# A change to a kernel

A Trainium2 kernel in raw Bass. Each change is traced through the code before it is run; then its result is given, and at the end why.

## The inputs

From the reference program:

~~~python
D_MODEL = 1024
BATCH = 1
SEQ = 256
DEPTH = 2
N_MIXERS = 2
N_SSM_LAYERS = (DEPTH + 1) // 2
N_ATTN_LAYERS = DEPTH // 2
RMS_EPS = 1e-6
SSM_GROUP = 16
SSM_GROUPS = D_MODEL // SSM_GROUP
SSM_STATE = 64
STEP_MIN = 1e-3
STEP_MAX = 1e-1
ATTN_HEAD_DIM = 64
ATTN_HEADS = D_MODEL // ATTN_HEAD_DIM
DILATED_GROUPS = ((128, 1), (512, 4), (2048, 16))
N_DIL_GROUPS = len(DILATED_GROUPS)
QKV_COLS = N_DIL_GROUPS * 3 * ATTN_HEADS * ATTN_HEAD_DIM
ATTN_BLOCK = 128
ROPE_THETA = 10000.0
PEER_HEADS = 8
PEER_N_KEYS = 128
PEER_N_EXPERTS = PEER_N_KEYS * PEER_N_KEYS
PEER_KEY_DIM = 256
PEER_HALF = PEER_KEY_DIM // 2
PEER_TOPK = 16
PEER_CHUNK = 128
kernel_name = "hybrid_s5_dilated_attn_peer"
_drawn_inputs = setup_inputs
def setup_inputs(seed: int = 0) -> dict:
    key = jax.random.key(seed)
    ks = jax.random.split(key, 20)
    f32 = jnp.float32
    nrm = jax.random.normal
    nA, nB = N_SSM_LAYERS, N_ATTN_LAYERS
    G, P, H = SSM_GROUPS, SSM_STATE, SSM_GROUP
    x = nrm(ks[0], (BATCH, SEQ, D_MODEL), f32)
    norm_mix = 1.0 + 0.02 * nrm(ks[1], (DEPTH, D_MODEL), f32)
    norm_ffn = 1.0 + 0.02 * nrm(ks[2], (DEPTH, D_MODEL), f32)
    norm_final = 1.0 + 0.02 * nrm(ks[3], (D_MODEL,), f32)
    s5_lam_re = -0.5 + 0.01 * nrm(ks[4], (nA, G, P), f32)
    s5_lam_im = jnp.pi * jnp.arange(P, dtype=f32) + 0.01 * nrm(ks[5], (nA, G, P), f32)
    s5_log_step = jax.random.uniform(ks[6], (nA, G), f32,
                                     minval=math.log(STEP_MIN), maxval=math.log(STEP_MAX))
    s5_b_re = nrm(ks[7], (nA, G, P, H), f32) * (2 * H) ** -0.5
    s5_b_im = nrm(ks[8], (nA, G, P, H), f32) * (2 * H) ** -0.5
    s5_c_re = nrm(ks[9], (nA, G, H, P), f32) * (2 * P) ** -0.5
    s5_c_im = nrm(ks[10], (nA, G, H, P), f32) * (2 * P) ** -0.5
    s5_d = nrm(ks[11], (nA, D_MODEL), f32)
    s5_w_glu = nrm(ks[12], (nA, D_MODEL, 2 * D_MODEL), f32) * D_MODEL ** -0.5
    attn_w_qkv = nrm(ks[13], (nB, D_MODEL, QKV_COLS), f32) * D_MODEL ** -0.5
    attn_w_o = nrm(ks[14], (nB, ATTN_HEADS * ATTN_HEAD_DIM, D_MODEL), f32) * (
        ATTN_HEADS * ATTN_HEAD_DIM) ** -0.5
    peer_w_q = nrm(ks[15], (DEPTH, D_MODEL, PEER_HEADS * PEER_KEY_DIM), f32) * D_MODEL ** -0.5
    peer_sub_keys = nrm(ks[16], (DEPTH, PEER_HEADS, 2, PEER_N_KEYS, PEER_HALF), f32) * PEER_HALF ** -0.5
    peer_u = nrm(ks[17], (DEPTH, PEER_N_EXPERTS, D_MODEL), f32) * D_MODEL ** -0.5
    peer_v = nrm(ks[18], (DEPTH, PEER_N_EXPERTS, D_MODEL), f32) * PEER_HEADS ** -0.5
    return {"x": x, "norm_mix": norm_mix, "norm_ffn": norm_ffn, "norm_final": norm_final,
            "s5_lam_re": s5_lam_re, "s5_lam_im": s5_lam_im, "s5_log_step": s5_log_step,
            "s5_b_re": s5_b_re, "s5_b_im": s5_b_im, "s5_c_re": s5_c_re, "s5_c_im": s5_c_im,
            "s5_d": s5_d, "s5_w_glu": s5_w_glu, "attn_w_qkv": attn_w_qkv, "attn_w_o": attn_w_o,
            "peer_w_q": peer_w_q, "peer_sub_keys": peer_sub_keys, "peer_u": peer_u,
            "peer_v": peer_v}
def setup_inputs(seed=0):
    import zlib
    import numpy as np
    out = dict(_drawn_inputs(seed))
    spreads = {}
    factors = {}
    for name, (base, spread) in spreads.items():
        noise = np.random.default_rng([zlib.crc32(name.encode()), seed]).standard_normal(out[name].shape)
        drawn = base * np.exp(spread * noise) if base else spread * noise
        out[name] = __import__('jax').numpy.asarray(drawn.astype(out[name].dtype))
    for name, factor in factors.items():
        out[name] = (out[name] * factor).astype(out[name].dtype)
    return out
~~~

## The kernel

This version passes the check below. Parts that the changes do not touch are left out, as marked.

~~~python
from collections import namedtuple
from contextlib import ExitStack
import numpy as np
import concourse.bass as bass
from concourse import mybir
F32 = mybir.dt.float32
U32 = mybir.dt.uint32
ALU = mybir.AluOpType
ACT = mybir.ActivationFunctionType
AX = mybir.AxisListType
P = 128
D = 1024
SEQ = 256
NC = SEQ // P
KT = D // P
# ... lines 16 to 22 left out
HEADS, DH = 16, 64
DILATED = ((128, 1), (512, 4), (2048, 16))
NG = len(DILATED)
PH, NKEYS, TOPK = 8, 128, 16
QUARTERS = 4
QH, QHP = PH // QUARTERS, 2 * PH // QUARTERS
# ... lines 29 to 33 left out
QUAD = 4
TG = P // QUAD
QUADS = STEPS // QUAD
QPQ = QUADS // QUARTERS
BLOCK = 512
# ... lines 39 to 52 left out
TopK = namedtuple("TopK", "stop itop itopf best pos posi posj posij posf gsum grec found gex S2 cand eq")
# ... lines 54 to 57 left out
def norm_event(layer, c, ffn):
    return 4 * layer + 2 * c + ffn
def build(nc, x, gains, lam, b_in, b_state, c_out, d_skip, w_glu, w_qkv, w_o, w_q, keys, experts, consts,
          masks, out):
    ctx = ExitStack()
    with ctx:
# ... lines 64 to 67 left out
        X = sb("X", [P, NC, D])
        H = sb("H", [P, D])
        Hrep = sb("Hrep", [P, QUAD, D])
        hT = sb("hT", [P, KT, P])
        gT = sb("gT", [P, KT, P])
        gains_at = [sb("gain_mix", [P, D]), sb("gain_ffn", [P, D])]
# ... lines 74 to 79 left out
        lay = sb("lay", [P, NC, 2, QUAD, QUADS])
# ... lines 81 to 86 left out
        S = sb("S", [P, 2, 2, TG])
        zs = sb("zs", [P, 5, PAIRS])
        conv = sb("conv", [P, KT, 32])
        stat = sb("stat", [P, 8])
# ... lines 91 to 96 left out
        ps = ctx.enter_context(nc.psum_tensor("ps", [P, 8, 512], F32))
# ... lines 98 to 131 left out
        sig = view(area, 12288, D)
        craw = view(ringmem, 0, 2, PAIRS, GH)
        small = view(ringmem, 1024, 28, PAIRS)
        tmpc = view(ringmem, 2048, 4, PAIRS, GH)
        BS = wt[:, 0, 0:4, :].rearrange("p k n -> p (k n)").rearrange(
            "p (i w c) -> p i w c", i=PAIRS, w=2)
        wq_ring = [view(ringmem, 4096 * i, KT, BLOCK) for i in (2, 3)]
        wglu = [wt[:, 1]] + [view(ringmem, 4096 * i, KT, BLOCK) for i in (1, 2, 3)]
        (lre, lim, step, xr, sn, cs, lr, li, lm1, dn, rdn, ta, tb, tc, td, cre, cim, cre2, cim2, absf,
# ... lines 141 to 146 stand in the diff
        def top_k_places(small, big):
            best, pos, posi, posj = [view(small, 192 + 32 * i, QH, TOPK) for i in range(4)]
            return TopK(stop=view(small, 0, QHP, TOPK), itop=view(small, 64, QHP, TOPK).bitcast(U32),
                        itopf=view(small, 128, QHP, TOPK), best=best, pos=pos.bitcast(U32),
                        posi=posi.bitcast(U32), posj=posj.bitcast(U32),
                        posij=view(small, 256, 2, QSTEPS).bitcast(U32),
                        posf=view(small, 320, 2 * QSTEPS), gsum=view(small, 416, QH),
                        grec=view(small, 418, QH), found=view(small, 420, 2, QSTEPS),
                        gex=view(small, 384, QH, TOPK), S2=view(big, 0, QHP, NKEYS),
# ... lines 156 to 168 left out
        QT = view(area, 9216, NG, 4, P)
# ... lines 170 to 183 left out
        h_half = sem("h_half")
# ... lines 185 to 191 left out
        gain_in = [sem("gain_mix_in"), sem("gain_ffn_in")]
# ... lines 193 to 196 left out
        glu_used = sem("glu_used")
        wq_in = [sem(f"wq_in{i}") for i in range(2)]
        wq_used = sem("wq_used")
# ... lines 200 to 203 left out
        root_ready = sem("root_ready")
        normed = sem("normed")
        turned = sem("turned")
# ... lines 207 to 241 left out
        glu_done = sem("glu_done")
# ... lines 243 to 247 left out
        gate_exp = sem("gate_exp")
# ... lines 249 to 252 left out
        hrep_ready = sem("hrep_ready")
# ... lines 254 to 280 left out
        class Gather:
            def __init__(self, slot):
                self.slot, self.done = slot, 0
            def at(self, phase, n):
                if phase is None:
                    return
                end = STEPS * phase + 2 * min(n, PAIRS_G)
                while self.done < end:
                    self.slot(self.done)
                    self.done += 1
# ... lines 291 to 295 left out
        def event(ph, i, heads=(0, QH)):
            if ph == 0 and i == 0:
                return heads[1]
            last_phase = ph == 2 * NC - 1 and (i > 0 or heads[1] > 1)
            return QUARTERS * ph + i + 2 + last_phase
        FIRST = [(0, 0, (h, h + 1)) for h in range(QH)]
        LAST = [(2 * NC - 1, 0, (h, h + 1)) for h in range(QH)]
        BANKS0 = (5, 6, 7, 4)
# ... lines 304 to 323 left out
        def _(sp):
            def load_gain(n):
                which = n % 2
                sp.dma_start(gains_at[which][:, :],
                             gains[n:n + 1, :].to_broadcast([P, D])).then_inc(gain_in[which], 16)
# ... lines 329 to 332 left out
            sp.dma_start(X[:, 0, :], x[0:P, :]).then_inc(x_in[0], 16)
# ... lines 334 to 338 left out
            def weights(layer, c, first, last):
                for i in range(first, last):
                    n = item(layer, c, i)
                    if layer == 0:
                        src = w_glu[i] if i < WQ0 else w_q[0, i - WQ0]
                    elif i < WO:
                        src = w_qkv[i]
                    elif i < WQ1:
                        src = w_o[i - WO]
                    else:
                        src = w_q[1, i - WQ1]
# ... lines 350 to 355 left out
                    sp.dma_start(wt[:, n % 2].rearrange("p k n -> p (k n)"), src).then_inc(w_in[n % 2], 16)
            def next_gain(e, n):
                sp.wait_ge(normed, e + 1)
# ... lines 359 to 365 left out
            sp.dma_start(X[:, 1, :], x[P:2 * P, :]).then_inc(x_in[1], 16)
            weights(0, 0, 5, 6)
            sp.wait_ge(glu_used, 4)
            for i in range(2):
                sp.dma_start(wq_ring[i].rearrange("p k n -> p (k n)"), w_q[0, 2 + i]).then_inc(wq_in[i], 16)
            weights(0, 1, 0, 1)
            next_gain(norm_event(0, 1, 0), 2)
            sp.wait_ge(idx_ready, event(0, QUARTERS - 1))
            weights(0, 1, 1, 8)
            next_gain(norm_event(0, 1, 1), 3)
# ... lines 376 to 383 left out
            next_gain(norm_event(1, 1, 0), 4)
            for c in range(NC):
                sp.wait_ge(out_ready, c + 1)
                sp.dma_start(out[c * P:(c + 1) * P, :], H[:, :]).then_inc(out_done, 16)
            sp.wait_ge(out_done, 16 * NC)
        @block.tensor
        def _(pe):
            def slot(s):
# ... lines 392 to 395 left out
                n, j = divmod(at, QUAD)
# ... lines 397 to 404 left out
                                         start=(n == 0), stop=(n == QUADS - 1), skip_group_check=True)
                last.then_inc(v_pe, 1)
            g = Gather(slot)
            def spread_block(phase, u, bank, behind):
                j, half = divmod(u, 2)
                rows_j = slice(TG * j, TG * (j + 1))
                if behind is not None:
# ... lines 412 to 420 stand in the diff
                    if SPREAD_TO[u] == 4:
                        pe.wait_ge(best_ready, event(phase, 0))
                    spread_block(phase, u, SPREAD_TO[u], SPREAD_BEHIND[u])
            def phase_end(phase):
                g.at(phase, PAIRS_G - 2)
                spread_next(phase + 1, (4, 5))
                g.at(phase, PAIRS_G - 1)
                spread_next(phase + 1, (6,))
                g.at(phase, PAIRS_G)
                spread_next(phase + 1, (7,))
            def turn(src, event):
                pe.wait_ge(normed, event + 1)
                for k in range(KT):
                    last = pe.transpose(ps[:, 2 + k // 4, (k % 4) * P:(k % 4 + 1) * P],
                                        src[:, k * P:(k + 1) * P], ident)
# ... lines 436 to 447 stand in the diff
                last.then_inc(turned, 1)
            def project(n, bank, act):
                pe.wait_ge(w_in[n % 2], 16 * (n // 2 + 1))
                for k in range(KT):
                    last = pe.matmul(ps[:, bank, :], act[:, k, :], wt[:, n % 2, k, :], start=(k == 0),
                                     stop=(k == KT - 1))
                last.then_inc(w_used, 1)
            def project_turned(n, bank, second_half=None, parts=(0, 1, 2, 3), done=None, w=None,
                               opens=True, ends=True):
                if w is None:
                    pe.wait_ge(w_in[n % 2], 16 * (n // 2 + 1))
                    w = wt[:, n % 2]
                for k in range(KT):
                    if k == KT // 2 and second_half is not None:
                        pe.wait_ge(hT_ready, second_half + 1)
                    for m in parts:
                        last = pe.matmul(ps[:, bank, m * P:(m + 1) * P], w[:, k, m * P:(m + 1) * P],
                                         hT[:, k, :], start=(opens and k == 0 and m == parts[0]),
                                         stop=(k == KT - 1), skip_group_check=True)
                if ends:
                    last.then_inc(done or w_used, 1)
            def peer_scores(gphase, layer, c, at_norm, at_wq):
                e, ph = norm_event(layer, c, 1), NC * layer + c
                g.at(gphase, at_norm + 2)
                turn(H, e)
# ... lines 473 to 475 left out
                for i in range(QUARTERS + 1):
# ... lines 477 to 481 left out
                    if i < QUARTERS:
                        project_turned(item(layer, c, (WQ0, WQ1)[layer] + i), 4 + i)
# ... lines 484 to 487 left out
            def last_first_scores(gphase, ph, e, at_wq):
# ... lines 489 to 491 left out
                project_turned(n, 4, parts=(0, 1), done=first_q)
# ... lines 493 to 496 left out
                project_turned(n, 5, parts=(2, 3))
# ... lines 498 to 500 left out
            def score_quarter(ph, i, heads=(0, QH)):
                pe.wait_ge(q_copied, event(ph, i, heads))
                bank = 4 + i + (heads == (1, 2))
                for m in range(2 * heads[0], 2 * heads[1]):
# ... lines 505 to 508 left out
            def last_scores():
                for i in range(1, QUARTERS):
                    n = item(1, NC - 1, WQ1 + i)
                    for half in range(2):
# ... lines 513 to 515 left out
                        project_turned(n, 4 + i, parts=(2 * half, 2 * half + 1), opens=(half == 0),
# ... lines 517 to 532 left out
            def s5_bu(c, m):
# ... lines 534 to 536 left out
                if m == ST // 2:
                    pe.wait_ge(hT_ready, norm_event(0, c, 0) + 1)
                for weights, half in ((WB, 1), (LB, 0)):
                    if c == 0 and half == 0:
                        pe.wait_ge(lb_ready, m + 1)
                    for i in range(2):
                        for r in range(2):
                            for q in range(PPT):
                                quad, at = slice(32 * q, 32 * (q + 1)), r * P + i * HALF
                                last = pe.matmul(ps[:, 4 + q, at:at + HALF],
                                                 weights[quad, 2 * m + i, r, :],
                                                 hT[quad, 2 * m + i, half * HALF:(half + 1) * HALF],
# ... lines 549 to 564 left out
            def s5_y(c, k):
# ... lines 566 to 581 left out
                for q in range(PPT):
                    quad = slice(32 * q, 32 * (q + 1))
                    last = pe.matmul(ps[quad, 2, 0:HALF], conv[quad, k, :], hT[quad, k, 0:HALF],
# ... lines 585 to 610 left out
            def first_scores():
                e = norm_event(0, 0, 1)
                turn_halves(H, e, 1)
                pe.wait_ge(half_copied, 2)
                def score(count, bank, i, parts=(0, 1, 2, 3)):
                    pe.wait_ge(q_copied, count)
                    for m in parts:
                        last = pe.matmul(ps[:, bank, m * P:(m + 1) * P], qT[:, i % 2, m, :],
                                         keysT[:, QHP * i + m, :], start=True, stop=True,
                                         skip_group_check=True)
                    last.then_inc(score_done, 1)
                project_turned(item(0, 0, WQ0), 4, e, parts=(0, 1), done=first_q)
# ... lines 623 to 641 stand in the diff
                pe.wait_ge(lamT_ready, 1)
                lam_to_channels(0)
                lam_to_channels(1)
                turn_halves(H, norm_event(0, 0, 0), 0)
                pe.wait_ge(half_copied, 1)
                pe.wait_ge(wb_in, 16)
                s5_bu(0, 0)
# ... lines 649 to 653 left out
                pe.wait_ge(hT_ready, norm_event(0, 0, 0) + 1)
# ... lines 655 to 666 left out
                    if k == KT - 2:
                        pe.wait_ge(bu_used, ST)
                        for n in range(k - 1):
                            glu_rest(n)
                glu_first(KT - 2, KT + 1)
                for n in range(KT - 3, KT - 1):
                    glu_rest(n)
# ... lines 674 to 679 stand in the diff
                pe.wait_ge(best_ready, event(0, 1))
                pe.wait_ge(score_copied, 1)
                s5_bu(c, 0)
                open_y()
                for m in range(ST):
                    g.at(gphase, S5_AT[m] + (1 if m else 2))
                    if m + 1 < ST:
# ... lines 687 to 763 left out
            def layer1(gphase, c):
                e = norm_event(1, c, 0)
                g.at(gphase, 1)
                pe.wait_ge(hrep_ready, 2 * QUAD * (gphase + 1))
                turn(H, e)
                for half in range(2):
                    base = QKV_AT[half]
                    for j in range(11):
                        g.at(gphase, base + j)
                        n = 9 * (2 * c + half) + j
                        if j < 9:
# ... lines 775 to 782 left out
                            project(item(1, c, QKV + 9 * half + j), 2 + j % 2, hT)
# ... lines 784 to 824 left out
        def _(act):
            steps = [0]
            def link(ins):
                steps[0] += 1
                ins.then_inc(act_step, 1)
                act.wait_ge(act_step, steps[0])
            def slot(s):
# ... lines 832 to 835 left out
                n, j = divmod(at, QUAD)
# ... lines 837 to 842 left out
                for i in range(2):
                    last = act.activation(S[:, u % 2, i, :], own, ACT.Copy,
                                          scale=lay[:, phase % NC, 1, j - 1 + i, n:n + 1])
# ... lines 846 to 848 left out
                if beside_heads(phase, at // 2):
                    link(act.activation(tanhs[:, b, :], gelu_args[:, b, :], ACT.Tanh))
                    for i in range(2):
                        half = halves[:, b, i:i + 1]
                        last = act.activation(gelus[:, b, i:i + 1], tanhs[:, b, i:i + 1], ACT.Identity,
                                              bias=half, scale=half)
# ... lines 855 to 859 left out
                act.wait_ge(gelu_ready, u + 1)
                for i in range(2):
                    last = act.activation(S[:, u % 2, i, :], S[:, u % 2, i, :], ACT.Copy,
                                          scale=gelus[:, u % 2, i:i + 1])
                last.then_inc(s_ready, 1)
            g = Gather(slot)
            def copy_block(phase, u, bank):
# ... lines 867 to 874 stand in the diff
                    copy_block(phase, u, SPREAD_TO[u])
            def phase_end(phase):
                g.at(phase, PAIRS_G)
                act.wait_ge(dots_ready, PAIRS_G * (phase + 1))
                copy_next(phase + 1, (4, 5, 6))
                g.at(phase + 1, 1)
                copy_next(phase + 1, (7,))
            def root(e):
                act.wait_ge(var_ready, e + 1)
                act.activation(stat[:, 2:3], stat[:, 1:2], ACT.Sqrt).then_inc(root_ready, 1)
            def copy_turn(dst, src_ready, count, done):
                act.wait_ge(src_ready, count)
                act.copy(dst[:, :, :].rearrange("p k t -> p (k t)"), banks(2, 4)).then_inc(done, 1)
            def copy_half(half, event, use):
                if half == 0:
# ... lines 890 to 896 stand in the diff
                    last = act.copy(dst.rearrange("p k t -> p (k t)"), src)
                last.then_inc((half_copied, hT_ready)[half], 1)
            def by_parity(dst, src):
                return act.copy(dst.rearrange("p k (b a) -> p k b a", b=2),
                                src.rearrange("p (k a b) -> p k b a", a=HALF, b=2))
            def peer_scores(gphase, layer, c, at_norm, at_wq):
                e, ph = norm_event(layer, c, 1), NC * layer + c
# ... lines 904 to 906 left out
                copy_turn(hT, turned, e + 1, hT_ready)
# ... lines 908 to 916 left out
                gate_quarter(ph, 0)
            def last_first_gates(gphase, ph, at_wq):
# ... lines 919 to 927 left out
                for h in range(QH):
                    g.at(gphase, HEAD_GATE[h])
                    gate_quarter(*LAST[h])
            def copy_query(ph, i, n):
                act.wait_ge(w_used, n + 1)
                if i >= 2:
                    act.wait_ge(score_done, event(ph, i - 2))
                act.copy(qT[:, i % 2].rearrange("p k t -> p (k t)"),
                         ps[:, 4 + i, :]).then_inc(q_copied, 1)
# ... lines 937 to 944 stand in the diff
                n, at = QPQ * i + QPQ // QH * heads[0], TOPK * heads[0]
                act.wait_ge(sel_ready, e)
                for j in range(QUAD):
                    for r in range(QUAD):
                        last = act.copy(lay[TG * r:TG * (r + 1), ph % NC, :, j, n:n + width],
                                        sel[TG * j:TG * (j + 1), :, at + width * r:at + width * (r + 1)])
                    if e == 1:
                        link(last)
                        act.copy(rows[:, 0, j, 0:width],
                                 lay[:, 0, 0, j, 0:width]).then_inc((first_rows, idx_ready)[j == QUAD - 1], 1)
                if e == 1:
                    return
                link(last)
                act.copy(rows[:, ph % NC, :, n:n + width],
                         lay[:, ph % NC, 0, :, n:n + width]).then_inc(idx_ready, 1)
            def last_gates():
                ph = 2 * NC - 1
                for n in range(PAIRS_G):
                    g.at(ph, n)
                    for i in range(1, QUARTERS):
                        if n == LATE_AT[i][1] + 1:
                            copy_query(ph, i, item(1, NC - 1, WQ1 + i))
                        if n == LAST_PARTS[TOPK_PARTS * i + TOPK_PARTS - 1]:
                            gate_quarter(ph, i)
# ... lines 969 to 975 left out
            def table(m):
# ... lines 977 to 982 left out
                act.activation(cosT[:, q, :], cosT[:, q, :], ACT.Sin, bias=half_pi[:, 0:1], scale=-TWO_PI)
                act.activation(sinT[:, q, :], sinT[:, q, :], ACT.Sin, scale=TWO_PI).then_inc(tab_act, 1)
            def place_c(n):
                act.wait_ge(c_ready, n + 1)
                for a in range(2):
                    half = slice(STATE * a, STATE * (a + 1))
                    act.activation((CW, CL)[n // 2][half, :, n % 2, GH * a:GH * (a + 1)], tmpc[half, n],
                                   ACT.Copy, scale=(1.0, -1.0)[n % 2]).then_inc(cw_ready, 1)
            def base_y(c, k):
                act.activation(ps[:, 2, 0:P], hT[:, k, :], ACT.Copy,
                               scale=skip[:, k:k + 1]).then_inc(y_base, 1)
# ... lines 994 to 1011 left out
            def first_layer0():
# ... lines 1013 to 1034 left out
                for half in range(2):
                    act.wait_ge(glu_used, 2 * half + 1)
                    act.activation(sig[:, half * BLOCK:(half + 1) * BLOCK], ps[:, half, :],
                                   ACT.Sigmoid).then_inc(sig_ready, 1)
                e = norm_event(0, 0, 1)
                root(e)
                copy_half(0, e, 1)
                copy_half(1, e, 1)
                root(norm_event(0, 1, 0))
                def copy_q(i, bank, parts=slice(0, QHP)):
                    act.copy(qT[:, i % 2, parts].rearrange("p k t -> p (k t)"),
                             ps[:, bank, P * parts.start:P * parts.stop]).then_inc(q_copied, 1)
# ... lines 1047 to 1063 stand in the diff
                copy_q(1, BANKS0[1])
                for i in range(2):
                    last = act.copy(late_scores[i].rearrange("p a n -> p (a n)"), ps[:, BANKS0[2 + i], :])
                last.then_inc(score_copied, 1)
                g.at(0, PARTS0_AT[0])
                act.wait_ge(turned, norm_event(0, 1, 0) + 1)
                for half in range(2):
                    last = by_parity(hT[:, 4 * half:4 * half + 4, :], ps[:, 2 + half, :])
                last.then_inc(hT_ready, 1)
                g.at(0, PARTS0_AT[3])
                gate_quarter(0, 1, apart=(0, PARTS0_AT[3] + 1))
            def layer0(gphase, c):
                e = norm_event(0, c, 0)
                link(act.activation(MS[:, :, 0:1], ramp[:, 0:PPD].unsqueeze(2), ACT.Copy, scale=0.0))
# ... lines 1078 to 1081 left out
                for z in (P3, P4):
                    act.activation(z[:, :, 0:1], ramp[:, 0:PPD].unsqueeze(2), ACT.Copy, scale=0.0)
                open_states(0)
                base_y(c, 0)
                for n in range(S5_AT[0] + 1, S5_AT[ST] + 1):
                    g.at(gphase, n)
                    if n in PARTS0_AT[7::4]:
                        gate_quarter(0, PARTS0_AT.index(n) // TOPK_PARTS + 1, apart=(0, n + 1))
# ... lines 1090 to 1099 left out
                act.activation(sig, banks(6, 8), ACT.Sigmoid).then_inc(sig_ready, 1)
                peer_scores(gphase, 0, c, NORM1_AT, WQ_AT)
            def exp_p(c, half, h):
                u, n = HEADS * c + NH * half + h, NG * P * (c + 1)
                act.wait_ge(nmx_ready, u + 1)
                act.activation(SS[u % 2][:, 0:n], SS[u % 2][:, 0:n], ACT.Exp, bias=nmx[:, u:u + 1],
                               scale=DH ** -0.5, accum_out=den[:, u:u + 1]).then_inc(p_ready, 1)
# ... lines 1107 to 1112 left out
            def layer1(gphase, c):
                e = norm_event(1, c, 0)
                g.at(gphase, 2)
                copy_turn(hT, turned, e + 1, hT_ready)
                for half in range(2):
                    base = QKV_AT[half]
                    for j in range(9 + 3):
                        g.at(gphase, base + j)
                        if half == 0 and base + j in PARTS_AT[3::4]:
                            gate_quarter(c + 1, PARTS_AT.index(base + j) // TOPK_PARTS + 1,
                                         apart=(gphase, base + j + 1))
                        if j >= 1 and j <= 9 and (j - 1) % 3 == 2:
                            act.wait_ge(w_used, item(1, c, QKV + 9 * half + j))
                            gr = (j - 1) // 3
                            dst = V0[:, gr, half * BLOCK:(half + 1) * BLOCK] if c == 0 else V1[:, gr, :]
                            act.copy(dst, ps[:, 2 + (j - 1) % 2, :]).then_inc(acc_v, 1)
                        if j >= 3 and (j - 3) % 3 < 2:
# ... lines 1130 to 1132 left out
                            dst = (QT[:, gr] if k == 0 else
                                   K0[:, gr, 4 * half:4 * half + 4, :] if c == 0 else K1[:, gr])
                            act.copy(dst.rearrange("p m t -> p (m t)"), ps[:, 4 + m % 2, :]).then_inc(qk_copied, 1)
                    base = HEADS_AT + HALF_AT * half
                    if half == 0:
                        g.at(gphase, PARTS_AT[-1])
                        gate_quarter(c + 1, QUARTERS - 1, apart=(gphase, PARTS_AT[-1] + 1))
# ... lines 1140 to 1149 left out
            act.activation(step, small[:, 2, :], ACT.Exp).then_inc(lam_act, 1)
            act.wait_ge(lam_dve, 1)
            act.activation(mag1, xr, ACT.Exp)
            act.activation(mag, xr, ACT.Exp, scale=2.0).then_inc(lam_act, 1)
            act.wait_ge(lam_dve, 2)
            act.activation(sn, frac1, ACT.Sin, scale=TWO_PI).then_inc(lam_act, 1)
            act.wait_ge(zeroed, 6)
            link(act.activation(absf, frac1, ACT.Abs))
            act.activation(cs, absf, ACT.Sin, bias=half_pi[:, 0:1], scale=-TWO_PI).then_inc(lam_act, 1)
# ... lines 1159 to 1164 left out
            root(norm_event(1, 0, 0))
            layer1(1, 0)
            phase_end(1)
            root(norm_event(1, 1, 0))
# ... lines 1169 to 1174 left out
        def _(pool):
# ... lines 1176 to 1182 left out
            def link(ins):
                steps[0] += 1
                ins.then_inc(pool_step, 1)
                pool.wait_ge(pool_step, steps[0])
# ... lines 1187 to 1196 left out
            def c_plane(n):
# ... lines 1198 to 1200 left out
                first, second, op = ((re, im, ALU.subtract), (im, re, ALU.add))[n % 2]
# ... lines 1202 to 1221 left out
            for s in range(2 * NC * STEPS):
                phase, at = divmod(s, STEPS)
                n, j = divmod(at, QUAD)
                if s < QUAD - 1:
                    pool.wait_ge(first_rows, s + 1)
                if at % QSTEPS == (QUAD - 1 if s < QUAD else 0):
# ... lines 1228 to 1230 left out
                if s in (4, 6):
                    pool.wait_ge(wq_used, s // 2 - 1)
# ... lines 1233 to 1239 left out
        def _(v):
            steps = [0]
            def link(ins):
                steps[0] += 1
                ins.then_inc(dve, 1)
                v.wait_ge(dve, steps[0])
            def slot(s):
                u, second = divmod(s, 2)
                phase, at = divmod(s, STEPS)
                n, j = divmod(at, QUAD)
# ... lines 1250 to 1255 left out
                if n == 0:
                    v.wait_ge(hrep_ready, 2 * QUAD * phase + 2 * j + 2)
                v.wait_ge(landed[i], 16 * (s // RING + 1))
                last = v.tensor_tensor_reduce(ring[:, i, 0:D], ring[:, i, 0:D], hrep(phase, j),
                                              1.0, 0.0, ALU.mult, ALU.add, dots[:, b, second:second + 1])
                if not second:
                    return
                if beside_heads(phase, at // 2):
# ... lines 1264 to 1267 left out
                    link(v.tensor_scalar(arg, arg, GELU_X3, GELU_X, ALU.mult, ALU.add))
# ... lines 1269 to 1271 left out
            def peer_end(phase):
# ... lines 1273 to 1277 left out
                v.tensor_tensor(X[:, c, :], X[:, c, :], banks(0, 2), ALU.add).then_inc(peer_done, 1)
            def norm_sum(c):
                link(v.tensor_tensor_reduce(gflat, X[:, c, :], X[:, c, :], 1.0, 0.0, ALU.mult,
                                            ALU.add, stat[:, 0:1]))
                v.tensor_scalar(stat[:, 1:2], stat[:, 0:1], 1.0 / D, EPS, ALU.mult,
                                ALU.add).then_inc(var_ready, 1)
            def norm_scale(c, e, done, h_free, count):
                which = e % 2 if e < 8 else 0
                v.wait_ge(root_ready, e + 1)
                link(v.reciprocal(stat[:, 3:4], stat[:, 2:3]))
                v.wait_ge(gain_in[which], 16 * (min(e, 8) // 4 + 1))
                if count:
                    v.wait_ge(h_free, count)
                v.scalar_tensor_tensor(out=H[:, :], in0=X[:, c, :], scalar=stat[:, 3:4],
                                       in1=gains_at[which][:, :], op0=ALU.mult, op1=ALU.mult).then_inc(done, 1)
            def norm(gphase, start, c, e, done, h_free, count):
                norm_sum(c)
                g.at(gphase, start + 1)
                norm_scale(c, e, done, h_free, count)
            def norm_halves(c, e, between=None):
                link(v.tensor_tensor_reduce(gflat, X[:, c, :], X[:, c, :], 1.0, 0.0, ALU.mult,
                                            ALU.add, stat[:, 0:1]))
                v.tensor_scalar(stat[:, 1:2], stat[:, 0:1], 1.0 / D, EPS, ALU.mult,
                                ALU.add).then_inc(var_ready, 1)
                if between is not None:
                    between()
                v.wait_ge(root_ready, e + 1)
                link(v.reciprocal(stat[:, 3:4], stat[:, 2:3]))
                v.wait_ge(gain_in[e % 2], 16)
                for half in range(2):
                    cols = slice(half * 512, (half + 1) * 512)
                    v.scalar_tensor_tensor(out=H[:, cols], in0=X[:, c, cols], scalar=stat[:, 3:4],
                                           in1=gains_at[e % 2][:, cols], op0=ALU.mult,
                                           op1=ALU.mult).then_inc((h_half, normed)[half], 1)
            def s5_lambda():
# ... lines 1313 to 1318 left out
                link(v.tensor_scalar(whole2, turns2, ROUND, -ROUND, ALU.add, ALU.add))
                v.tensor_tensor(fracs, turns2, whole2, ALU.subtract).then_inc(lam_dve, 1)
                v.wait_ge(lam_dve, 2)
            def s5_tables():
# ... lines 1323 to 1326 left out
                link(v.tensor_scalar(cosT[:, q, :], sinT[:, q, :], ROUND, -ROUND, ALU.add, ALU.add))
# ... lines 1328 to 1333 left out
            def whole_turns(m):
                q = slice(PPT * m, PPT * (m + 1))
                v.wait_ge(x_ready, m)
                v.tensor_scalar(cosT[:, q, :], sinT[:, q, :], ROUND, -ROUND, ALU.add,
                                ALU.add).then_inc(whole_ready, 1)
            def s5_norms():
                v.tensor_tensor(ta, lre, lre, ALU.mult)
                link(v.tensor_tensor(tb, lim, lim, ALU.mult))
                link(v.tensor_tensor(dn, ta, tb, ALU.add))
                v.reciprocal(rdn, dn)
            def s5_coef():
                s5_norms()
                v.wait_ge(step_ready, 1)
                link(v.tensor_scalar(lm1, lr, -1.0, None, ALU.add))
# ... lines 1348 to 1351 left out
                v.tensor_tensor(cre, ta, tb, ALU.add)
# ... lines 1353 to 1361 left out
                v.tensor_tensor(cim2, tc, td, ALU.add).then_inc(coef_ready, 1)
            def s5_lb(m):
# ... lines 1364 to 1374 left out
                v.tensor_tensor(l_im, l_im, LC, ALU.add).then_inc(lb_ready, 1)
# ... lines 1376 to 1378 left out
            def s5_rotate(c, m):
# ... lines 1380 to 1388 left out
                link(v.tensor_tensor(T1, T1, T2, ALU.add))
# ... lines 1390 to 1392 left out
                for src, zm in ((T1, zmre), (T2, zmim)):
                    first = by_pair(src)[:, :, 0:1]
                    last = v.tensor_tensor(first, first, zm[:, PPD * m:PPD * (m + 1)].unsqueeze(2), ALU.add)
                link(last)
            def s5_scan(c, m):
# ... lines 1398 to 1402 left out
                link(v.tensor_tensor_scan(flat[3], flat[0], flat[1], 0.0, ALU.mult, ALU.add))
                v.tensor_tensor_scan(flat[4], flat[0], flat[2], 0.0, ALU.mult, ALU.add).then_inc(scanned, 1)
# ... lines 1405 to 1413 left out
            def first_rotate(m):
# ... lines 1415 to 1425 left out
                v.tensor_tensor(T1, T1, T2, ALU.add)
                link(v.tensor_tensor(T4, T4, T3, ALU.subtract))
            def first_scan(m):
                v.wait_ge(mg_ready, m + 1)
                for src, dst, ready in ((T1, ZR, zr_ready), (T4, ZI, zi_ready)):
                    v.tensor_tensor_scan(dst.rearrange("p q t -> p (q t)"),
                                         MG[m % 2].rearrange("p q t -> p (q t)"),
                                         src.rearrange("p q t -> p (q t)"), 0.0,
                                         ALU.mult, ALU.add).then_inc(ready, 1)
# ... lines 1435 to 1445 left out
                v.tensor_tensor(SI[:, :, 1:HALF + 1], by_pair(Q2), by_pair(T3), ALU.add).then_inc(prod_ready, 1)
            def first_layer0():
# ... lines 1448 to 1457 left out
                        first_rotate(m + 1)
                for half in range(2):
                    cols = slice(half * BLOCK, (half + 1) * BLOCK)
                    v.wait_ge(sig_ready, half + 1)
                    v.wait_ge(glu_used, 2 + 2 * half)
                    if half == 0:
                        link(v.tensor_tensor(sig[:, cols], sig[:, cols], ps[:, 3, :], ALU.mult))
# ... lines 1465 to 1476 stand in the diff
                    g.at(gphase, n)
                    if n in PARTS0_AT:
                        i, part = divmod(PARTS0_AT.index(n), TOPK_PARTS)
                        top_k_part(0, i + 1, part)
                    if n == S5_AT[0]:
                        v.wait_ge(z0_ready, ST)
                        v.tensor_tensor(zmre, z0re, mag, ALU.mult)
# ... lines 1484 to 1486 left out
                    if n - 1 in S5_AT[1:ST]:
                        s5_scan(c, S5_AT.index(n - 1))
                    if n == S5_AT[0] + 1:
                        s5_rotate(c, 0)
                    if n in S5_AT[1:ST]:
                        s5_rotate(c, S5_AT.index(n))
                g.at(gphase, GLU_AT + 5)
# ... lines 1494 to 1500 stand in the diff
                for part in range(TOPK_PARTS):
                    g.at(gphase, start + part)
                    top_k_part(ph, i, part, heads)
            def top_k_part(ph, i, part, heads=(0, QH)):
                (best_of_halves, sum_pairs, best_of_sums, find_experts)[part](ph, i, heads)
            def best_of_halves(ph, i, heads):
# ... lines 1507 to 1510 left out
                else:
                    bank = 4 + i + (heads == (1, 2)) if ph else 4 if heads == (0, 1) else BANKS0[i]
# ... lines 1513 to 1515 left out
                v.wait_ge(score_done, event(ph, i, heads) if ph or i == 0 else event(0, QUARTERS - 1))
                halves = range(2 * heads[0], 2 * heads[1])
# ... lines 1518 to 1524 left out
            def sum_pairs(ph, i, heads):
                w = top_k_at(ph, i)
                halves = range(2 * heads[0], 2 * heads[1])
# ... lines 1528 to 1533 left out
                hs = slice(*heads)
                ms = slice(2 * heads[0], 2 * heads[1])
                pairs = w.stop.rearrange("p (h two) k -> p h two k", two=2)
                v.tensor_copy(w.itopf[:, ms], w.itop[:, ms])
                shape = [P, heads[1] - heads[0], TOPK, TOPK]
                link(v.tensor_tensor(w.cand.rearrange("p h (i j) -> p h i j", j=TOPK)[:, hs],
                                     spread(pairs[:, hs, 0, :], 3, shape),
                                     spread(pairs[:, hs, 1, :], 2, shape), ALU.add))
            def best_of_sums(ph, i, heads):
                w = top_k_at(ph, i)
                cand2 = w.S2.rearrange("p (h two) n -> p h (two n)", two=2)
                hs = slice(*heads)
                for h in range(*heads):
                    last = v.max(w.best[:, h, 0:8], w.cand[:, h, :])
                link(last)
                for h in range(*heads):
# ... lines 1550 to 1552 left out
                for h in range(*heads):
                    last = v.max(w.best[:, h, 8:16], cand2[:, h, :])
                link(last)
                v.tensor_tensor(w.gex[:, hs], w.best[:, hs],
                                w.best[:, hs, 0:1].to_broadcast([P, heads[1] - heads[0], TOPK]),
                                ALU.subtract).then_inc(best_ready, 1)
                for h in range(*heads):
                    last = v.max_index(w.pos[:, h, 8:16], w.best[:, h, 8:16], cand2[:, h, :])
                link(last)
            def find_experts(ph, i, heads):
                w = top_k_at(ph, i)
                e, nh = event(ph, i, heads), heads[1] - heads[0]
                ihalves = w.itopf.rearrange("p (h two) k -> p h two k", two=2)
                hs, steps = slice(*heads), slice(TOPK * heads[0], TOPK * heads[1])
# ... lines 1567 to 1580 left out
                link(v.tensor_reduce(w.found[:, :, steps], eq, AX.X, ALU.add))
                if e > 1:
                    v.wait_ge(idx_ready, e - 1)
                v.scalar_tensor_tensor(out=sel[:, 0, steps], in0=w.found[:, 0, steps], scalar=float(NKEYS),
                                       in1=w.found[:, 1, steps], op0=ALU.mult, op1=ALU.add)
                v.wait_ge(gate_exp, e)
                link(v.tensor_reduce(w.gsum[:, hs], w.gex[:, hs], AX.X, ALU.add))
                link(v.reciprocal(w.grec[:, hs], w.gsum[:, hs]))
                v.tensor_tensor(sel[:, 1, steps].rearrange("p (h k) -> p h k", h=nh), w.gex[:, hs],
# ... lines 1590 to 1595 left out
            def rope(c, half, j):
# ... lines 1597 to 1613 left out
                v.tensor_tensor(rr[:, :, hi], ra[:, :, hi], rb[:, :, lo], ALU.add).then_inc(roped, 1)
            def attn_mask(c, half, h):
# ... lines 1616 to 1620 left out
                v.tensor_tensor_reduce(SS[u % 2][:, 0:n], banks(2, 5)[:, at:at + n], mask[:, 0:n],
                                       1.0, NEG, ALU.add, ALU.max, mx[:, u:u + 1]).then_inc(s_masked, 1)
# ... lines 1623 to 1625 left out
            def attn_scale(c, half):
# ... lines 1627 to 1629 left out
                link(v.reciprocal(rden[:, u:u + NH], den[:, u:u + NH]))
# ... lines 1631 to 1633 left out
            def layer1(gphase, c):
                norm(gphase, 0, c, norm_event(1, c, 0), normed, h_spread, 2 * QUAD * (2 + c))
# ... lines 1636 to 1655 left out
                v.tensor_tensor(X[:, c, :], X[:, c, :], banks(4, 6), ALU.add).then_inc(wo_done, 1)
                v.wait_ge(wo_done, c + 1)
                norm(gphase, WO_AT + 3, c, norm_event(1, c, 1), normed, None, 0)
# ... lines 1659 to 1663 left out
                        g.at(gphase, HEAD_PARTS[h][part])
                        top_k_part(LAST[h][0], 0, part, LAST[h][2])
            s5_lambda()
            s5_tables()
            s5_step()
            whole_turns(1)
            v.wait_ge(x_in[0], 16)
# ... lines 1671 to 1676 stand in the diff
            v.wait_ge(peer_done, 1)
            layer1(1, 0)
            peer_end(1)
            v.wait_ge(peer_done, 2)
            layer1(2, 1)
            peer_end(2)
            v.wait_ge(peer_done, 3)
            other_quarters(3)
            norm(3, LAST_NORM, 0, 8, out_ready, h_spread, 2 * QUAD * 4)
# ... lines 1686 to 1688 left out
def _constants():
# ... lines 1690 to 1693 left out
    con[:, C_REP:C_REP + P] = np.tile(np.eye(TG), (QUAD, QUAD))
# ... lines 1695 to 1758 left out
~~~

## The check

Each version is built for the chip and then run in the instruction-level simulator with its race detector on. The run must end, and the outputs must be finite and agree with the reference within bounds. A version can fail by a data race, a semaphore race, a deadlock, NaN or inf, wrong values, a read of memory that it has not written, or a refusal by the build. The simulator fills memory that was never written with NaN and refuses most reads of bytes that still belong to an earlier tile.

## Change 1, to the kernel above

~~~diff
--- before.py
+++ after.py
@@ -141,6 +141,7 @@
          mag1) = [small[:, i, :] for i in (0, 1) + tuple(range(3, 22))]
         turns2, whole2, fracs = [small[:, i:i + 2, :] for i in (22, 24, 26)]
         frac1, frac = fracs[:, 0, :], fracs[:, 1, :]
+        root0 = stat[:, 4:5]
         gflat = gT[:, :, :].rearrange("p k t -> p (k t)")
         qT = view(area, 14336, 2, QHP, P)
         qs = sb("qs", [P, 512])
@@ -412,9 +413,9 @@
                     pe.wait_ge(hrep_ready, 2 * QUAD * phase + behind + 1)
                 pe.matmul(ps[:, bank, :], rep[rows_j, :], H[rows_j, half * 512:(half + 1) * 512],
                           start=True, stop=True, skip_group_check=True).then_inc(h_spread, 1)
-            def spread_first():
+            def spread_first(blocks):
                 pe.wait_ge(normed, norm_event(0, 0, 1) + 1)
-                for u in range(2 * QUAD):
+                for u in blocks:
                     spread_block(0, u, u % 4, u - 4 if u >= 4 else None)
             def spread_next(phase, blocks):
                 for u in blocks:
@@ -436,12 +437,12 @@
                 last.then_inc(turned, 1)
             def turn_halves(src, event, use):
                 for half in range(2):
-                    if half == 0:
-                        pe.wait_ge(h_half, use + 1)
+                    if half == 0 or use:
+                        pe.wait_ge(h_half, use + half + 1)
                     else:
                         pe.wait_ge(normed, event + 1)
                     for k in range(4 * half, 4 * half + 4):
-                        last = pe.transpose(ps[:, 2 + half, (k % 4) * P:(k % 4 + 1) * P],
+                        last = pe.transpose(ps[:, 3 - half if use else 2 + half, (k % 4) * P:(k % 4 + 1) * P],
                                             src[:, k * P:(k + 1) * P], ident)
                     if half == 0:
                         last.then_inc(half_turned, 1)
@@ -623,19 +624,22 @@
                 pe.wait_ge(keys_in, 16)
                 score(1, 4, 0, (0, 1))
                 pe.wait_ge(con_in, 16)
-                spread_first()
+                spread_first(range(QUAD))
+                def ring_block(i):
+                    pe.wait_ge(wq_in[i - 2], 16)
+                    project_turned(None, BANKS0[i], done=wq_used, w=wq_ring[i - 2])
+                ring_block(2)
+                spread_first(range(QUAD, 2 * QUAD))
                 project_turned(item(0, 0, WQ0), BANKS0[0], parts=(2, 3))
                 score(2, BANKS0[0], 0, (2, 3))
+                g.at(0, 1)
                 pe.wait_ge(best_ready, 1)
-                for i in (2, 3):
-                    pe.wait_ge(wq_in[i - 2], 16)
-                    project_turned(None, BANKS0[i], done=wq_used, w=wq_ring[i - 2])
-                g.at(0, 1)
+                ring_block(3)
+                g.at(0, 2)
                 score(3, BANKS0[2], 2)
                 score(4, BANKS0[3], 3)
-                g.at(0, 2)
+                g.at(0, 3)
                 project_turned(item(0, 0, WQ0 + 1), BANKS0[1])
-                g.at(0, 3)
                 score(5, BANKS0[1], 1)
             def first_layer0():
                 lam_rows()
@@ -674,6 +678,7 @@
                 glu_first(KT - 1, KT + 1)
                 first_scores()
             def layer0(gphase, c):
+                pe.wait_ge(hrep_ready, 2 * QUAD)
                 turn(H, norm_event(0, c, 0))
                 g.at(gphase, S5_AT[0])
                 pe.wait_ge(hT_ready, norm_event(0, c, 0) + 1)
@@ -867,8 +872,8 @@
                 j, half = divmod(u, 2)
                 act.wait_ge(h_spread, 2 * QUAD * phase + u + 1)
                 act.copy(hrep(phase, j)[:, half * 512:(half + 1) * 512], ps[:, bank, :]).then_inc(hrep_ready, 1)
-            def spread_h():
-                for u in range(2 * QUAD):
+            def spread_h(blocks):
+                for u in blocks:
                     copy_block(0, u, u % 4)
             def copy_next(phase, blocks):
                 for u in blocks:
@@ -890,7 +895,7 @@
                     act.wait_ge(half_turned, use + 1)
                 else:
                     act.wait_ge(turned, event + 1)
-                dst, src = hT[:, 4 * half:4 * half + 4, :], ps[:, 2 + half, :]
+                dst, src = hT[:, 4 * half:4 * half + 4, :], ps[:, 3 - half if use else 2 + half, :]
                 if use == 0:
                     last = by_parity(dst, src)
                 else:
@@ -937,8 +942,8 @@
             def gate_quarter(ph, i, heads=(0, QH), apart=None):
                 e, gex = event(ph, i, heads), top_k_at(ph, i).gex
                 act.wait_ge(best_ready, e)
-                act.activation(gex[:, heads[0]:heads[1]], gex[:, heads[0]:heads[1]],
-                               ACT.Exp).then_inc(gate_exp, 1)
+                act.activation(gex[:, heads[0]:heads[1]], gex[:, heads[0]:heads[1]], ACT.Exp,
+                               scale=root0 if ph == 0 else 1.0).then_inc(gate_exp, 1)
                 if apart:
                     g.at(*apart)
                 width = QPQ // QH * (heads[1] - heads[0])
@@ -1047,17 +1052,18 @@
                 act.wait_ge(first_q, 1)
                 copy_q(0, 4, slice(0, 2))
                 act.wait_ge(z0_ready, ST)
-                spread_h()
+                spread_h(range(QUAD))
                 gate_quarter(*FIRST[0])
+                spread_h(range(QUAD, 2 * QUAD))
                 act.wait_ge(w_used, item(0, 0, WQ0) + 1)
                 copy_q(0, BANKS0[0], slice(2, 4))
-                gate_quarter(*FIRST[1])
-                act.wait_ge(wq_used, 1)
+                g.at(0, 1)
                 act.wait_ge(score_done, 2)
                 copy_q(2, BANKS0[2])
-                g.at(0, 1)
+                g.at(0, 2)
                 act.wait_ge(wq_used, 2)
                 copy_q(3, BANKS0[3])
+                gate_quarter(*FIRST[1])
                 g.at(0, 3)
                 act.wait_ge(w_used, item(0, 0, WQ0 + 1) + 1)
                 act.wait_ge(score_done, 4)
@@ -1465,12 +1471,19 @@
                     else:
                         v.tensor_tensor(sig[:, BLOCK:896], sig[:, BLOCK:896], ps[:, 2, P:512], ALU.mult)
                         link(v.tensor_tensor(sig[:, 896:D], sig[:, 896:D], ps[:, 4, 0:P], ALU.mult))
-                    last = v.tensor_tensor(X[:, 0, cols], X[:, 0, cols], sig[:, cols], ALU.add)
-                last.then_inc(glu_done, 1)
-                v.wait_ge(glu_done, 1)
-                norm_halves(0, norm_event(0, 0, 1))
+                    v.tensor_tensor(X[:, 0, cols], X[:, 0, cols], sig[:, cols], ALU.add).then_inc(glu_done, 1)
+                    if half == 0:
+                        v.wait_ge(gain_in[1], 16)
+                    v.wait_ge(glu_done, half + 1)
+                    v.tensor_tensor(H[:, cols], X[:, 0, cols], gains_at[1][:, cols], ALU.mult).then_inc(h_half, 1)
+                e = norm_event(0, 0, 1)
+                norm_sum(0)
+                v.wait_ge(root_ready, e + 1)
+                link(v.reciprocal(root0, stat[:, 2:3]))
                 v.wait_ge(x_in[1], 16)
                 norm_sum(1)
+                v.wait_ge(turned, e + 1)
+                v.tensor_scalar(H[:, :], H[:, :], root0, None, ALU.mult).then_inc(normed, 1)
                 top_k(None, 0, *FIRST[0])
             def layer0(gphase, c):
                 for n in range(PARTS0_AT[0], S5_AT[ST] + 1):
@@ -1494,7 +1507,7 @@
                 v.wait_ge(sig_ready, 3)
                 link(v.tensor_tensor(sig, sig, banks(4, 6), ALU.mult))
                 v.tensor_tensor(X[:, c, :], X[:, c, :], sig, ALU.add).then_inc(glu_done, 1)
-                v.wait_ge(glu_done, c + 1)
+                v.wait_ge(glu_done, c + 2)
                 norm(gphase, NORM1_AT, c, norm_event(0, c, 1), normed, None, 0)
                 top_k(gphase, WQ_AT + 2, c, 0)
             def top_k(gphase, start, ph, i, heads=(0, QH)):
@@ -1671,6 +1684,7 @@
             norm_halves(0, 0, lambda: whole_turns(2))
             first_layer0()
             norm_scale(1, norm_event(0, 1, 0), normed, h_spread, 2 * QUAD)
+            g.at(0, 2)
             top_k(None, 0, *FIRST[1])
             layer0(0, 1)
             peer_end(0)
~~~

### Trace

1. The hunks in order.
 - `root0 = stat[:, 4:5]` is a new name in an existing [P,8] tensor.
 - `spread_first`/`spread_h` take block ranges.
 - `turn_halves` with use=1 waits on `h_half` 2 and 3 and writes bank 3, then bank 2. `copy_half` mirrors the banks.
 - `first_scores` on PE puts ring block 2 between the spread halves and moves ring block 3 and the gather points.
 - PE `layer0` gains a wait `hrep_ready >= 8`.
 - `gate_quarter` gets `scale=root0` for phase 0.
 - ACT's first-layer order changes, and its `wq_used, 1` wait goes.
 - DVE writes unscaled H by halves, computes `root0`, and scales H later.
 - The glu_done target becomes `c + 2`.
 - DVE gets `g.at(0, 2)` before the second head's top-k.

2. Arithmetic. hT for phase 0 now holds x·gain without the row factor. Scores come from `pe.matmul(ps[:, bank, ...], qT..., keysT...)`, so the token is the output partition and each row is off by the positive factor 1/root0. Ranking is unchanged. `gex` holds best minus best0, and Exp with `scale=root0` restores it. All four phase 0 quarters use this hT, the `late_scores` ones included, and all pass through `gate_quarter` with ph == 0. H itself is scaled before the spread, so expert dots see the true norm.

3. Counts. h_half is 1 from event 0, then 2 and 3, and PE waits 2 and 3. `normed` is 1, then 2 from the scaling, matching `norm_event(0,0,1)+1`. glu_done is 1 and 2, then 3 in `layer0(0,1)`, where `c + 2` is 3. Hidden glu_done waits, if any, cannot be judged.

4. Can H be overwritten while event 0's transposes still read it? DVE waits `glu_used, 2` before half 0. Those matmuls follow the transposes on PE, and the Trainium skill's TensorE page has matmuls completing in program order. Half 0's transposes of event 1 read columns 0–511 while DVE writes 512–1023, which are disjoint. The in-place scaling waits `turned, e + 1` = 2, which follows both halves' reads. `root0` is linked before that use.

5. PSUM in the swapped turn. DVE's half 0 reads `ps[:, 3, :]` with a link, then increments h_half to 2, and only then does PE write bank 3. Half 1 reads banks 2 and 4, then h_half becomes 3 and PE writes bank 2. The unswapped order would have hit bank 2 during that read. Bank 4's projection follows the h_half 3 wait. ACT reads `3 - half`, the same banks.

6. stat columns. `norm_sum(1)` rewrites columns 0 and 1 after `root_ready, 2`, so ACT has read column 1. ACT's second root writes column 2 after var_ready 3, later than the linked reciprocal. Column 3 is used only by norm_scale and, for event 0, by norm_halves. Column 4 has no other printed user. A `[P,1]` fp32 scale or scalar is legal on both engines.

7. Early bank use. Spread blocks 0–3 take banks 0–3. Banks 0 and 1 were read by the Sigmoids before `sig_ready` 2, which DVE met before h_half 3. Banks 2 and 3 are covered by hT_ready, waited inside the first `project_turned`. Ring block 2 writes bank 7 without the old best_ready wait. Does anything still read bank 7? PE has met normed 2, so earlier DVE reads are over; q_copied 1 covers earlier ACT reads. Ring block 3 writes bank 4, whose head 0 scores DVE reads; `best_ready, 1` still stands ahead of it.

8. The removed `wq_used, 1`. ACT's `copy_q(2, BANKS0[2])` now waits score_done 2. That score is issued on PE after ring block 2, so bank 7 is complete. It also releases qT[:, 0], read by scores 1 and 2. `copy_q(3)` keeps `wq_used, 2`. The q_copied order 1..5 matches PE's scores: head 0, head 1, quarter 2, quarter 3, quarter 1.

9. Is there a cycle at the start?
 - PE spreads 0–3 after normed 2. That needs turned 2, x_in[1] and root_ready 2, none behind the spread. SP's printed X[:, 1] load precedes its glu_used wait; its lines 359–365 are hidden.
 - ACT copies 0–3 (hrep_ready 4), then gates head 0 after best_ready 1, which needs score_done 1, issued before the spread.
 - PE blocks 4–7 need hrep_ready 1..4, already given.
 - DVE `norm_scale` needs h_spread 8, which PE supplies without waiting for head 0's gate.
 - ACT copies 4–7 (hrep_ready 8), then copy_q for parts 2,3, giving q_copied 2 and score_done 2.

10. Gather trips. `g.at(0,2)` on DVE runs slots 0–3. These need hrep_ready 2, 4, 6, 8 and landed gathers. Pool issues s = 0..3 on first_rows and idx_ready from head 0's gate alone; s = 4 and 6 need wq_used 1 and 2. ACT runs pair 0, copies query 2, runs pair 1, copies query 3, then gates head 1. PE runs pair 0, ring block 3, pair 1. DVE's top-k for head 1 needs score_done 2 and gate_exp 2. ACT reaches gate_exp 2 after wq_used 2, which needs only pair 0 and best_ready 1. Pair 2 (slots 4, 5) is requested by ACT and PE at `g.at(0, 3)` and by DVE in layer0, after both heads. Head 0 covers 16 slots, so six slots need no head 1 data. No cycle appears.

11. V banks 0 and 1 are first written by PE's `g.at(0,1)`. They held spread blocks 4 and 5. ACT copies those before head 0/1's second copy_q, and PE has met q_copied 2. The layer0 wait `hrep_ready, 8` likewise protects banks 2 and 3 from event 2's turn. H's rewrite for event 2 waits h_spread 8.

12. DVE waits `gain_in[1], 16` earlier than before. The load line is hidden, but it precedes SP's printed glu_used wait, since no later printed SP line up to event 2 loads gain 1. The next overwrite of that gain waits a later normed.

13. Weighing. No fault is found. The riskiest access is the in-place scaling of H beside PE's transposes, closed by `v.wait_ge(turned, e + 1)`. Next is the bank swap, closed by h_half following each read. Residual doubt is in the hidden waits on glu_done and in SP's lines. The forecast is a pass.

Verdict before the run: it passes the check (chance of passing: 85 in 100).

### Result

The version passed the check. It also gave the right result on a Trainium2 chip.

## Why change 1 passed

A near version failed with a data race:

~~~text
PsumBankConflict: PSUM bank conflict (core 0): PE WRITE(ps) and the earlier DVE READ(ps) both use PSUM bank 2, partitions 0-31, and nothing orders them: the earlier instruction is DVE instruction #123 and engine PE is only synchronized with DVE instructions through #122.
Prior Instruction I-10041 : DVE TensorTensor wait:S[glu_used]>=4 out=[dt.float32@area_set+12800:[[15904, 128], [1, 384]]] in=[dt.float32@area_set+12800:[[15904, 128], [1, 384]], dt.float32@ps_set+1152:[[4096, 128], [1, 384]]] op=AluOpType.mult 
[cut]
~~~

From that version to this one:

~~~diff
--- before.py
+++ after.py
@@ -443,5 +443,5 @@
                         pe.wait_ge(normed, event + 1)
                     for k in range(4 * half, 4 * half + 4):
-                        last = pe.transpose(ps[:, 2 + half, (k % 4) * P:(k % 4 + 1) * P],
+                        last = pe.transpose(ps[:, 3 - half if use else 2 + half, (k % 4) * P:(k % 4 + 1) * P],
                                             src[:, k * P:(k + 1) * P], ident)
                     if half == 0:
@@ -896,5 +896,5 @@
                 else:
                     act.wait_ge(turned, event + 1)
-                dst, src = hT[:, 4 * half:4 * half + 4, :], ps[:, 2 + half, :]
+                dst, src = hT[:, 4 * half:4 * half + 4, :], ps[:, 3 - half if use else 2 + half, :]
                 if use == 0:
                     last = by_parity(dst, src)
~~~

The easiest place to break is the event 1 turn, which now overlaps the GLU. DVE raises `h_half` to 2 after GLU half 0, whose PSUM read is the linked `ps[:, 3, :]`. Only afterwards, in half 1, does it read `ps[:, 2, P:512]` and `ps[:, 4, 0:P]`, and then it raises `h_half` to 3.

PE starts its first four transposes at `h_half` 2, so they must avoid bank 2. `ps[:, 3 - half if use else 2 + half, ...]` sends them to bank 3. Bank 2 is written only after `pe.wait_ge(h_half, use + half + 1)` has met 3. `copy_half` uses the same index, so ACT reads the banks that PE wrote.

The near version kept `2 + half`. Its message names the DVE multiply with `S[glu_used]>=4` reading `ps_set+1152`, 384 wide. That is 2·512 + 128, the bank 2 read of half 1. PE was synchronized only through DVE #122, one instruction before it. The message does not print the PE instruction; likely it is a half 0 transpose.

The rule is in the message and in the Trainium skill's PSUM page: two engines need an order on one bank × quadrant, and a collision there is a hardware error. The chip run of this version was also right. The near version on a chip is not run.

The trace in hindsight. The forecast was right. Step 5 decided it, following both half reads and their `h_half` values, though step 13 ranked the in-place scaling of H above the bank swap.

Step 10 is false in "wq_used 2, which needs only pair 0 and best_ready 1". `ring_block(3)` also waits `wq_in[1]` at 16, and `score(2, ...)` before it on PE waits `q_copied` 2. ACT gives `q_copied` 2 before `g.at(0, 1)`, so the finding of no cycle stands.

Steps 3, 9 and 12 left hidden `glu_done` waits and SP lines open. Step 12's place for the gain 1 load, and step 11's first use of banks 0 and 1, rest on left-out lines. The pass shows that none of these broke the run.

To carry over. When a change signals PE after each half of a DVE loop, list the PSUM banks the later half still reads. Check that PE's first writes go to banks whose reads precede the signal, and that the reader of the result uses the same bank index.
